# A change to a kernel

A Trainium2 kernel in raw Bass. Each change is traced through the code before it is run; then its result is given, and at the end why.

## The inputs

From the reference program:

~~~python
D_MODEL = 1024
BATCH = 1
SEQ = 1024
DEPTH = 2
DEC_BATCH = 8
DEC_SEQ = 16
PAST_LEN = 2048
CHUNK = 64
N_MIXERS = 2
N_RWKV = (DEPTH + 1) // 2
N_ATT = DEPTH // 2
HEAD_DIM = 64
N_HEADS = D_MODEL // HEAD_DIM
RWKV_HEAD = 64
RWKV_HEADS = D_MODEL // RWKV_HEAD
DECAY_LORA = 64
ICLR_LORA = 64
VRES_LORA = 32
GATE_LORA = 160
LEFT_CHUNKS = 8
ATT_WINDOW = LEFT_CHUNKS * CHUNK
REL_MAX_PAST = 256
REL_SIZE = REL_MAX_PAST + CHUNK
D_FF = -(-8 * D_MODEL // (3 * 256)) * 256
RMS_EPS = 1e-6
LNX_EPS = 64e-5
NEG_INF = -1e30
kernel_name = "rwkv7_chunkband_hybrid_stream_step"
_drawn_inputs = setup_inputs
def setup_inputs(seed: int = 0) -> dict:
    key = jax.random.key(seed)
    ks = iter(jax.random.split(key, 48))
    f32 = jnp.float32
    def nrm(shape, scale):
        return scale * jax.random.normal(next(ks), shape, f32)
    def unif(shape, lo, hi):
        return jax.random.uniform(next(ks), shape, f32, minval=lo, maxval=hi)
    D, H, N = D_MODEL, RWKV_HEADS, RWKV_HEAD
    W = min(ATT_WINDOW, PAST_LEN)
    nv = max(N_RWKV - 1, 0)
    return {
        "x_prompt": nrm((BATCH, SEQ, D), 1.0),
        "x_sample": nrm((DEC_BATCH, DEC_SEQ, D), 1.0),
        "state_wkv": nrm((N_RWKV, DEC_BATCH, H, N, N), 0.2),
        "state_shift": nrm((N_RWKV, DEC_BATCH, D), 1.0),
        "cache_k": nrm((N_ATT, DEC_BATCH, W, N_HEADS, HEAD_DIM), 1.0),
        "cache_v": nrm((N_ATT, DEC_BATCH, W, N_HEADS, HEAD_DIM), 1.0),
        "norm_mix": 1.0 + nrm((DEPTH, D), 0.05),
        "norm_ffn": 1.0 + nrm((DEPTH, D), 0.05),
        "norm_final": 1.0 + nrm((D,), 0.05),
        "rwkv_mu": unif((N_RWKV, 6, D), 0.0, 1.0),
        "rwkv_w_rkv": nrm((N_RWKV, 3, D, D), D ** -0.5),
        "rwkv_w_out": nrm((N_RWKV, D, D), D ** -0.5),
        "rwkv_decay_w0": unif((N_RWKV, D), -6.0, 0.0),
        "rwkv_decay_w1": nrm((N_RWKV, D, DECAY_LORA), D ** -0.5),
        "rwkv_decay_w2": nrm((N_RWKV, DECAY_LORA, D), 0.1 * DECAY_LORA ** -0.5),
        "rwkv_iclr_a0": nrm((N_RWKV, D), 0.5),
        "rwkv_iclr_a1": nrm((N_RWKV, D, ICLR_LORA), D ** -0.5),
        "rwkv_iclr_a2": nrm((N_RWKV, ICLR_LORA, D), 0.1 * ICLR_LORA ** -0.5),
        "rwkv_vres_v0": nrm((nv, D), 0.5),
        "rwkv_vres_v1": nrm((nv, D, VRES_LORA), D ** -0.5),
        "rwkv_vres_v2": nrm((nv, VRES_LORA, D), 0.1 * VRES_LORA ** -0.5),
        "rwkv_gate_g1": nrm((N_RWKV, D, GATE_LORA), D ** -0.5),
        "rwkv_gate_g2": nrm((N_RWKV, GATE_LORA, D), GATE_LORA ** -0.5),
        "rwkv_k_k": 0.85 + nrm((N_RWKV, D), 0.05),
        "rwkv_k_a": 1.0 + nrm((N_RWKV, D), 0.05),
        "rwkv_r_k": nrm((N_RWKV, H, N), 0.1),
        "rwkv_lnx_w": 1.0 + nrm((N_RWKV, D), 0.05),
        "rwkv_lnx_b": nrm((N_RWKV, D), 0.02),
        "attn_w_qkv": nrm((N_ATT, D, 3 * D), D ** -0.5),
        "attn_w_out": nrm((N_ATT, D, D), D ** -0.5),
        "attn_rel_bias": nrm((N_ATT, N_HEADS, REL_SIZE), 0.5),
        "ffn_w_gu": nrm((DEPTH, D, 2 * D_FF), D ** -0.5),
        "ffn_w_down": nrm((DEPTH, D_FF, D), D_FF ** -0.5),
    }
def setup_inputs(seed=0):
    import zlib
    import numpy as np
    out = dict(_drawn_inputs(seed))
    spreads = {}
    factors = {'rwkv_decay_w1': 8.0, 'rwkv_decay_w2': 8.0, 'rwkv_lnx_b': 4.777}
    for name, (base, spread) in spreads.items():
        noise = np.random.default_rng([zlib.crc32(name.encode()), seed]).standard_normal(out[name].shape)
        drawn = base * np.exp(spread * noise) if base else spread * noise
        out[name] = __import__('jax').numpy.asarray(drawn.astype(out[name].dtype))
    for name, factor in factors.items():
        out[name] = (out[name] * factor).astype(out[name].dtype)
    return out
~~~

## The kernel

This version passes the check below. Parts that the changes do not touch are left out, as marked.

~~~python
from contextlib import ExitStack
import numpy as np
import concourse.bass as bass
from concourse import mybir
F32 = mybir.dt.float32
F32R = mybir.dt.float32r
ALU = mybir.AluOpType
ACT = mybir.ActivationFunctionType
AX = mybir.AxisListType
P = 128
D = 1024
KB = D // P
# ... lines 13 to 16 left out
DFF = 2816
HB = DFF // P
HD = 64
PAIRS = D // P
# ... lines 21 to 38 left out
class Chain:
    def __init__(self, eng, sem, turn=0, per=0, start=0):
        self.eng, self.sem, self.base, self.per, self.n = eng, sem, turn * per + start, per, 0
    def link(self, ins):
        self.n += 1
        ins.then_inc(self.sem, 1)
        self.eng.wait_ge(self.sem, self.base + self.n)
    def mark(self, ins):
        self.n += 1
        ins.then_inc(self.sem, 1)
    def gather(self):
        self.eng.wait_ge(self.sem, self.base + self.n)
    def close(self, what):
        assert self.n == self.per, f"{what}: {self.n} links a turn, not {self.per}"
# ... lines 53 to 57 left out
def split_weight(pool, mem, u, chain, n=1024):
# ... lines 59 to 63 left out
    s.w_split = sem("w_split")
    s.tile_done = sem("tile_done")
    s.pool_chain = sem("pool_chain")
# ... lines 67 to 78 left out
    def sem(name):
        held.append(nc.alloc_semaphore(f"{name}_{phase}"))
        return held[-1]
# ... lines 82 to 86 left out
class ThirdNorm:
    def __init__(self, mem, sem, gain, statistics, output, h_ready, banks):
        self.mem, self.gain, self.statistics, self.output = mem, VEC[gain], statistics, output
# ... lines 90 to 93 left out
    def cols(self, t):
# ... lines 95 to 106 left out
        j, mem = self.statistics.index(t), self.mem
# ... lines 108 to 116 left out
        j, mem = self.statistics.index(t), self.mem
# ... lines 118 to 122 left out
        j, mem = self.statistics.index(t), self.mem
# ... lines 124 to 133 left out
        mem, j = self.mem, self.output.index(t)
# ... lines 135 to 143 left out
        mem, j = self.mem, self.output.index(t)
# ... lines 145 to 155 left out
        mem, n = self.mem, KB * self.output.index(t) + k
# ... lines 157 to 159 left out
    def split(self, dve, t, after=None):
# ... lines 161 to 171 left out
        self.mem, self.tiles = mem, tiles
# ... lines 173 to 175 left out
        mem, norm = self.mem, self.norm
# ... lines 177 to 235 left out
        mem, norm = self.mem, self.norm
# ... lines 237 to 268 left out
def front_phase(nc, t, mem, o):
# ... lines 270 to 275 left out
    with ExitStack() as ctx:
        sem = phase_semaphores(nc, ctx, "front")
# ... lines 278 to 280 left out
        pool_chain, ident_ready, scaled_rows, eps_ready = sem("first_chain"), sem("ident_ready"), sem("scaled_rows"), sem("eps_ready")
# ... lines 282 to 369 left out
        def _(pool):
            chain = Chain(pool, pool_chain)
# ... lines 372 to 395 left out
            for j, (mu, blocks, what) in enumerate(MIXED):
                n0 = FIRST[j]
                if what in RKV:
                    with pool.Fori(0, 4) as i:
                        chain = Chain(pool, s.pool_chain, n0 - 2 + 2 * i, 1)
# ... lines 401 to 406 left out
                else:
                    chain = Chain(pool, s.pool_chain, n0 - 2, 1)
# ... lines 409 to 591 left out
        def _(dve):
# ... lines 593 to 638 left out
            for j, (mu, blocks, what) in enumerate(MIXED):
# ... lines 640 to 645 left out
                def lo(k):
                    dve.wait_ge(hi_done, 2 * (KB * j + k) + 2)
                    dve.tensor_tensor(mixed[1][:, k, 0:TP], mem.mt2[:, k % 2, 0:TP], mixed[0][:, k, 0:TP].bitcast(F32), ALU.subtract)
                    dve.tensor_tensor(mixed[1][:, k, TP:T].rearrange("p (b t) -> p b t", b=NS), streams(mem.mt2[:, k % 2, :]),
                                      mixed[0][:, k, TP:T].bitcast(F32).rearrange("p (b t) -> p b t", b=NS), ALU.subtract).then_inc(lo_done, 1)
# ... lines 651 to 683 left out
    m.cols = cut(256).rearrange("p (b c) -> p b c", b=4)
    m.m4 = cut(4)
    assert at == NCONST
def recurrence_constants(pool, sem, ap):
# ... lines 688 to 690 left out
    c = Chain(pool, sem)
# ... lines 692 to 697 left out
        c.link(pool.affine_select(out=v, in_=v, compare_op=ALU.is_ge, fill=0.0, base=0, pattern=[[-width, n], [0, width]], channel_multiplier=1))
        c.link(pool.affine_select(out=v, in_=v, compare_op=ALU.is_ge, fill=0.0, base=width - 1, pattern=[[width, n], [0, width]], channel_multiplier=-1))
# ... lines 700 to 707 left out
        c.link(pool.affine_select(out=m.eye[lo:hi], in_=m.eye[lo:hi], compare_op=ALU.is_equal, fill=0.0, base=0, pattern=[[-1, 64]], channel_multiplier=1))
# ... lines 709 to 718 left out
        c.link(pool.affine_select(out=v, in_=v, compare_op=ALU.is_ge, fill=0.0, base=0, pattern=[[-TS, 4]], channel_multiplier=1))
        c.link(pool.affine_select(out=v, in_=v, compare_op=ALU.is_ge, fill=0.0, base=TS - 1, pattern=[[TS, 4]], channel_multiplier=-1))
# ... lines 721 to 733 left out
    m.before, m.upto = m.sg, m.cum
# ... lines 735 to 784 left out
    for n, key in enumerate(first[2:]):
# ... lines 786 to 799 left out
    for key in out:
        if key[0] in PIECES:
# ... lines 802 to 811 left out
def recurrence_phase(nc, t, mem, o):
    m = recurrence_areas(mem)
    with ExitStack() as ctx:
        sem = phase_semaphores(nc, ctx, "scan")
# ... lines 816 to 818 left out
        dve_chain, pool_chain, lora_zero, oka_ready = sem("dve_chain"), sem("pool_chain"), sem("lora_zero"), sem("oka_ready")
# ... lines 820 to 857 left out
        def _(sp):
            def load_keys(q):
# ... lines 860 to 862 left out
                cols = slice(q * P, (q + 1) * P)
                if q:
                    sp.dma_start(m.k, mem.rkv_dram[1, cols, :]).then_inc(k_in, 16)
                sp.dma_start(m.lw[0:64, :], t["rwkv_decay_w2"][0][:, cols]).then_inc(lw_in, 16)
                sp.dma_start(m.lw[64:128, :], t["rwkv_iclr_a2"][0][:, cols]).then_inc(lw_in, 16)
                if not q:
                    sp.dma_start(m.k, mem.rkv_dram[1, cols, :]).then_inc(k_in, 16)
            def load(q):
# ... lines 871 to 874 left out
                cols = slice(q * P, (q + 1) * P)
                for n, (j, dst) in enumerate(((0, m.r), (2, m.v))):
                    for c in range(3):
                        if q and n + c:
                            sp.wait_ge(rv_in, 16 * (6 * q + 3 * n + c))
                        sp.dma_start(third(dst, c), third(mem.rkv_dram[j, cols, :], c)).then_inc(rv_in, 16)
            def gate_weights(p):
                if p:
                    sp.wait_ge(post_done, p)
                cols = slice(p * P, (p + 1) * P)
                sp.dma_start(m.lg[:, 0, :], t["rwkv_gate_g2"][0][0:P, cols]).then_inc(lg_in, 16)
                sp.dma_start(m.lg[96:128, 1, :], t["rwkv_gate_g2"][0][P:P + 32, cols]).then_inc(lg_in, 16)
# ... lines 887 to 924 left out
        def _(pool):
            pool.wait_ge(consts, 16)
            chain = Chain(pool, pool_chain)
            for what, pr, arg in ITEMS_ORDER:
# ... lines 929 to 953 left out
                elif what == "am":
# ... lines 955 to 957 left out
                    for q in range(2):
                        ins = pool.tensor_tensor(m.am[:, q, :, :], spread(m.ar[:, e, GROUPS[NG - 1][0] + q, 64:128], 4), m.cols, ALU.mult)
# ... lines 960 to 1219 left out
        def _(act):
            for key in ITEMS_ORDER:
# ... lines 1222 to 1241 left out
                elif what == "decays":
# ... lines 1243 to 1254 left out
                    act.copy(m.pc[:, e, 16:24], m.upto[:, TP:T].rearrange("p (n c) -> p n c", c=TS)[:, :, TS - 1]).then_inc(pc_ready, 1)
# ... lines 1256 to 1264 left out
                elif what == "center":
# ... lines 1266 to 1268 left out
                    act.copy(third(m.post2, arg), pb[:, 0:CW]).then_inc(piece_free[b], 1)
                elif what == "form":
# ... lines 1271 to 1279 left out
                    act.copy(tm[:, 0:64], bank[:, FORM_D, 0:64]).then_inc(tm_ready, 1)
                elif what == "invert" and arg[2] == 0:
# ... lines 1282 to 1284 left out
                    act.copy(m.q[:, 0:G, :], bank[:, MX, 0:G * 64].rearrange("p (q c) -> p q c", q=G)).then_inc(q_ready, 1)
                elif what == "init":
# ... lines 1287 to 1289 left out
                    act.copy(m.y[:, gb, 0:G, :], bank[:, MY, 0:G * 64].rearrange("p (q c) -> p q c", q=G)).then_inc(y_ready, 1)
# ... lines 1291 to 1296 left out
                elif what == "fin":
                    if pr:
                        act.wait_ge(fin_stored, 32 * pr)
                    act.copy(m.sfin, pb[:, 0:64]).then_inc(piece_free[b], 1)
                    act.wait_ge(piece_free[b], n + 1)
                    act.sem_inc(fin_ready, 1)
                elif what == "s0t":
                    act.copy(m.s0t[:, 4 * arg:4 * arg + 4, :], pb[:, 0:256].rearrange("p (b c) -> p b c", b=4)).then_inc(piece_free[b], 1)
                elif what == "nst":
                    act.copy(m.s0[:, 4 * arg:4 * arg + 4, :], pb[:, 0:256].rearrange("p (b c) -> p b c", b=4)).then_inc(piece_free[b], 1)
                    act.wait_ge(piece_free[b], n + 1)
                    act.sem_inc(ns_out, 1)
                elif what == "leave":
                    c0, G = GROUPS[arg]
                    act.wait_ge(serial_done, chunks_after(pr, arg))
                    act.copy(m.out[:, c0 * CHUNK:(c0 + G) * CHUNK], bank[:, OB, 0:G * CHUNK]).then_inc(o_ready, 1)
        @block.vector
        def _(dve):
# ... lines 1315 to 1319 left out
            chain = Chain(dve, dve_chain)
            for key in ITEMS_ORDER:
# ... lines 1322 to 1327 left out
                if what == "scan":
# ... lines 1329 to 1334 left out
                    dve.tensor_tensor(m.sg, m.cum, m.sg, ALU.subtract).then_inc(lme_ready, 1)
# ... lines 1336 to 1445 left out
def project_phase(nc, t, mem):
    with ExitStack() as ctx:
        sem = phase_semaphores(nc, ctx, "project")
        row_in, hi_done, lo_done = [sem("row_in0"), sem("row_in1")], sem("hi_done"), sem("lo_done")
        h_first, h_rest, w0_high, w0_split = sem("h_first"), sem("h_rest"), sem("w0_high"), sem("w0_split")
        w_load, w_split, pool_chain = [sem("w_load0"), sem("w_load1")], sem("w_split"), sem("pool_chain")
        proj = OutProjection(mem, sem, mem.w8, "ffn0")
# ... lines 1453 to 1458 left out
        def _(sp):
            def load(n):
                if n == 2:
                    sp.wait_ge(w0_split, 1)
                elif n > 2:
                    sp.wait_ge(w_split, n - 2)
# ... lines 1465 to 1483 left out
        def _(pool):
            chain = Chain(pool, pool_chain)
            for n, (high, low) in enumerate(targets):
# ... lines 1487 to 1492 left out
                pool.tensor_tensor(low, mem.stage[:, n % 2, :], high.bitcast(F32), ALU.subtract).then_inc(w_split, 1)
            proj.pool(pool)
        @block.tensor
        def _(pe):
            proj.tensor(pe, lambda m: pe.wait_ge(w_split, m) if m else pe.wait_ge(w0_split, 1), lambda k: pe.wait_ge(lo_done, k + 1))
        @block.scalar
        def _(act):
            act.wait_ge(mem.last_gated, 16)
            act.wait_ge(w_load[0], 16)
            act.copy(targets[0][0], mem.stage[:, 0, :]).then_inc(w0_high, 1)
            for k in range(KB):
                act.wait_ge(row_in[k % 2], 16 * (k // 2) + 16)
                act.copy(mem.xs[:, 0, k, :], mem.grow[:, k % 2, :]).then_inc(hi_done, 1)
            proj.scalar(act)
        @block.vector
        def _(dve):
            dve.wait_ge(w0_high, 1)
            dve.tensor_tensor(targets[0][1], mem.stage[:, 0, :], targets[0][0].bitcast(F32), ALU.subtract).then_inc(w0_split, 1)
            for k in range(KB):
                dve.wait_ge(hi_done, k + 1)
                dve.tensor_tensor(mem.xs[:, 1, k, :], mem.grow[:, k % 2, :], mem.xs[:, 0, k, :].bitcast(F32), ALU.subtract).then_inc(lo_done, 1)
# ... lines 1514 to 1555 left out
        self.mem, self.o = mem, o
# ... lines 1557 to 1577 left out
        mem, (i, half) = self.mem, divmod(u, 2)
# ... lines 1579 to 1597 left out
        mem, (i, half) = self.mem, divmod(u, 2)
# ... lines 1599 to 1608 left out
        mem, norm = self.mem, self.norm
# ... lines 1610 to 1641 left out
        mem, o = self.mem, self.o
# ... lines 1643 to 1649 left out
def ffn_phase(nc, t, mem, o, layer):
# ... lines 1651 to 1653 left out
    with ExitStack() as ctx:
        sem = phase_semaphores(nc, ctx, f"ffn_{layer}")
# ... lines 1656 to 1669 left out
        after = TailNorm(mem, sem, h_done) if layer == 0 else FinalNorm(mem, sem, h_done, o)
# ... lines 1671 to 1694 left out
        def _(sp):
            def load_gu(slot, b):
                cols = bass.ds(b * P + (DFF if slot in (A21, A22) else 0), P)
                sp.dma_start(mem.raw[:, slot, :].rearrange("p (k m) -> p k m", k=4),
                             gu[:, 4 * (slot % 2):4 * (slot % 2) + 4, cols]).then_inc(raw_in[slot], 16)
            def load_down(q, b):
                sp.dma_start(mem.raw[:, DW + q, :], down[bass.ds(b * P, P), 512 * q:512 * q + 512]).then_inc(raw_in[DW + q], 16)
# ... lines 1702 to 1722 left out
            if layer == 0:
                wqkv = t["attn_w_qkv"][0].rearrange("(k p) m -> p k m", p=P)
                for j, u in ((1, 1), (0, 0)):
                    sp.wait_ge(u_lo, 8 * TURNS - (1 if j else 0))
                    sp.dma_start(mem.raw[:, 2 * j:2 * j + 2, :].rearrange("p s (k m) -> p (s k) m", k=4), wqkv[:, :, u * D:u * D + P]).then_inc(next_in[j], 16)
# ... lines 1728 to 1730 left out
        def _(pool):
            def sums(g):
                hold(pool, pool_passed, raw_in[A21], 16 * g)
                hold(pool, pool_passed, raw_in[A22], 16 * g)
                pool.tensor_tensor(mem.sums[:, 0, :], mem.raw[:, A21, :], mem.raw[:, A22, :], ALU.add).then_inc(sum_ready, 1)
                hold(pool, pool_passed, raw_in[A11], 16 * g)
                hold(pool, pool_passed, sum_ready, 4 * g - 3)
                pool.tensor_tensor(mem.sums[:, 1, :], mem.sums[:, 0, :], mem.raw[:, A11, :], ALU.subtract).then_inc(sum_ready, 1)
            def third_sum(g):
                hold(pool, pool_passed, u_lo, 8 * g - 7)
                pool.tensor_tensor(mem.raw[:, A11, :], mem.raw[:, A11, :], mem.raw[:, A21, :], ALU.subtract).then_inc(sum_ready, 1)
            def fourth_sum(g):
                hold(pool, pool_passed, u_lo, 8 * g - 4)
                pool.tensor_tensor(mem.raw[:, A12, :], mem.raw[:, A12, :], mem.sums[:, 1, :], ALU.subtract).then_inc(sum_ready, 1)
            def low(i, g):
                hold(pool, pool_passed, u_hi, 8 * g - 8 + i)
                w = unit(i)
                pool.tensor_tensor(w[:, 1, :], UNIT_SOURCE[i], w[:, 0, :].bitcast(F32), ALU.subtract).then_inc(u_lo, 1)
            def low_down(q, g, to=None):
                hold(pool, pool_passed, d_hi, 2 * g - 1 + q)
                w = unit_d(q) if to is None else to
                pool.tensor_tensor(w[:, 1, :], mem.raw[:, DW + q, :], w[:, 0, :].bitcast(F32), ALU.subtract).then_inc(d_lo, 1)
            def low_first(n):
# ... lines 1754 to 1756 left out
                pool.tensor_tensor(w[:, 1, :], UNIT_SOURCE[i], w[:, 0, :].bitcast(F32), ALU.subtract).then_inc(u_lo, 1)
# ... lines 1758 to 1795 left out
            if layer == 0:
                chain = Chain(pool, next_hi)
                for n, (j, free) in enumerate(((1, 8 * TURNS - 1), (0, 8 * TURNS))):
# ... lines 1799 to 1804 left out
                    pool.tensor_tensor(w[:, 1, :], frm, w[:, 0, :].bitcast(F32), ALU.subtract).then_inc(next_split, 1)
# ... lines 1806 to 1948 left out
        def _(act):
            def high(i, g, used):
# ... lines 1951 to 1956 left out
                act.copy(unit(i)[:, 0, :], UNIT_SOURCE[i]).then_inc(u_hi, 1)
            def high_down(q, g, to=None):
                act.wait_ge(raw_in[DW + q], 16 * g)
                w = unit_d(q) if to is None else to
                act.copy(w[:, 0, :], mem.raw[:, DW + q, :]).then_inc(d_hi, 1)
            def high_first(n, used):
# ... lines 1963 to 1969 left out
                act.copy(mem.ring[:, U_AT[at]][:, 0, :], UNIT_SOURCE[i]).then_inc(u_hi, 1)
            def high_x(n, values, operand):
                act.wait_ge(tf_ready, n)
                act.copy(operand[0], values).then_inc(t_hi, 1)
            def high_outer(g):
# ... lines 1975 to 1977 left out
                act.copy(outer(mem.hid[:, 0, :]), outer(hf)).then_inc(hh_ready, 1)
            def high_inner(g):
# ... lines 1980 to 1982 left out
                act.copy(third(mem.hid[:, 0, :], 1), third(hf, 1)).then_inc(hh_ready, 1)
            def turn(g, last):
                act.wait_ge(u_done, 8 * g - 7)
                act.wait_ge(h1_ready, g)
                act.copy(s1, bank(SA)).then_inc(s1_ready, 1)
# ... lines 1988 to 2005 left out
                else:
# ... lines 2007 to 2010 left out
                    act.copy(third(mem.hid_last[:, 0, :], 0), third(hf, 0)).then_inc(last_hi, 1)
                    act.wait_ge(h3_ready, g + 1)
                    act.copy(third(mem.hid_last[:, 0, :], 2), third(hf, 2)).then_inc(last_hi, 1)
# ... lines 2014 to 2016 left out
                    act.copy(third(mem.hid_last[:, 0, :], 1), third(hf, 1)).then_inc(last_hi, 1)
            def first_turn():
# ... lines 2019 to 2026 left out
                act.copy(mem.hid[:, 0, 0:2 * CW], hf[:, 0:2 * CW]).then_inc(hh_ready, 1)
                high_x(2, T1F, T1)
                act.wait_ge(h3_ready, 1)
                act.copy(third(mem.hid[:, 0, :], 2), third(hf, 2)).then_inc(hh_ready, 1)
# ... lines 2031 to 2033 left out
                act.copy(s1, bank(SA)).then_inc(s1_ready, 1)
# ... lines 2035 to 2048 left out
                high(1, 2, 4)
                high_outer(1)
                high(2, 2, 8)
                high_inner(1)
                high(3, 2, 6)
                high(4, 2, 7)
# ... lines 2055 to 2068 left out
        def _(dve):
# ... lines 2070 to 2072 left out
            def low_hidden(g, n, take):
                dve.wait_ge(hh_ready, 2 * g + n)
                dve.tensor_tensor(take(mem.hid[:, 1, :]), take(hf), take(mem.hid[:, 0, :]).bitcast(F32), ALU.subtract).then_inc(hid_part, 1)
# ... lines 2076 to 2089 left out
            def end(g, add, last):
# ... lines 2091 to 2098 left out
                if last:
                    for n, c in enumerate((0, 2)):
                        dve.wait_ge(last_hi, n + 1)
                        dve.tensor_tensor(third(mem.hid_last[:, 1, :], c), third(hf, c), third(mem.hid_last[:, 0, :], c).bitcast(F32), ALU.subtract).then_inc(last_lo, 1)
# ... lines 2103 to 2110 left out
                if last:
                    dve.wait_ge(last_hi, 3)
                    dve.tensor_tensor(third(mem.hid_last[:, 1, :], 1), third(hf, 1), third(mem.hid_last[:, 0, :], 1).bitcast(F32), ALU.subtract).then_inc(last_lo, 1)
                else:
                    dve.wait_ge(hh_ready, 2 * g + 2)
                    dve.tensor_tensor(third(mem.hid[:, 1, :], 1), third(hf, 1), third(mem.hid[:, 0, :], 1).bitcast(F32), ALU.subtract).then_inc(hid_ready, 1)
            def value(operand, to):
                dve.tensor_tensor(to, operand[0].bitcast(F32), operand[1].bitcast(F32), ALU.add).then_inc(xf_ready, 1)
            def low_x(n, values, operand):
                dve.wait_ge(t_hi, n)
                dve.tensor_tensor(operand[1], values, operand[0].bitcast(F32), ALU.subtract).then_inc(t_lo, 1)
            def first_turn():
# ... lines 2123 to 2129 left out
                dve.tensor_tensor(T3F, T3F, T1F, ALU.subtract).then_inc(tf_ready, 1)
                dve.wait_ge(xf_ready, 3)
                dve.wait_ge(tf_ready, 1)
                dve.tensor_tensor(T1F, T1F, T2F, ALU.subtract).then_inc(tf_ready, 1)
# ... lines 2134 to 2139 left out
                dve.tensor_tensor(mem.hid[:, 1, :], hf, mem.hid[:, 0, :].bitcast(F32), ALU.subtract).then_inc(hid_ready, 1)
# ... lines 2141 to 2143 left out
                dve.tensor_tensor(T4F, T4F, T2F, ALU.subtract).then_inc(tf_ready, 1)
# ... lines 2145 to 2185 left out
QKV_TILES = 3 * PAIRS
# ... lines 2187 to 2189 left out
    what, i = item(N)
# ... lines 2191 to 2201 left out
def gemm_fill(p):
    out = []
    for u in range(3):
        n = 3 * p + u
        out.append([("LW", n + 1)])
        for c in range(3):
            for k in range(KB):
                unit = [("G", p, u, c, k)]
                if k in (2, 6) and c < 2:
                    unit.append(("W", n + 1, 2 * c + k // 4))
# ... lines 2212 to 2218 left out
def tail_fill():
    out = [[("S", k)] for k in range(PAIRS - 1)]
    out[0].insert(0, ("LW", QKV_TILES + 1))
    for q in range(4):
        out[q].append(("W", QKV_TILES + 1, q))
    out[4].append(("LW", QKV_TILES + 2))
# ... lines 2225 to 2243 left out
def attention_order():
    out = [("LW", 2), ("HS", 0), ("LBT", 0), ("LBS", 0), ("LCV", 0, 0), ("LCK", 0), ("LCK", 1)]
    out += [("W", 2, q) for q in range(4)]
    for c in range(3):
        out += [("Q0", c)] + [("G", 0, 1, c, k) for k in range(KB)]
    rest = gemm_fill(0)
    out += [key for unit in rest for key in unit if key[0] != "LW" or key[1] > 2
            if not (key[0] == "G" and key[2] < 2) and not (key[0] == "W" and key[1] < 3)]
# ... lines 2252 to 2273 left out
    N = NI * PAIRS
    out += slot(N, [], []) + [("D", N - 1), ("S", PAIRS - 1)]
    for n in range(QKV_TILES + 2, QKV_TILES + KB + 2):
        if n + 1 < QKV_TILES + KB + 2:
            out.append(("LW", n + 1))
        out += [("W", n, q) for q in range(4)]
    out.append(("P", 0))
    units = {}
    for key in out:
        if key[0] in ("T", "V", "D"):
            units[key] = (len(units) % 2, len(units) // 2)
    return out, units
ATTENTION_ORDER, TURN_UNIT = attention_order()
def gemm_unit(p, u, c):
    i = 3 * (u - 1) + c if p == 0 else 6 + 9 * (p - 1) + 3 * u + c
    return i % 2, i // 2
def attention_phase(nc, t, mem, o):
# ... lines 2291 to 2296 stand in the diff
        q0_done, q0_ready = sem("q0_done"), sem("q0_ready")
        g_done, g_free = [sem("g_done6"), sem("g_done7")], [sem("g_free6"), sem("g_free7")]
        turn_done, turn_free = [sem("turn_done4"), sem("turn_done5")], [sem("turn_free4"), sem("turn_free5")]
        qs_ready, kc_ready, sc_done, sm_ready, ex_ready = (sem(x) for x in ("qs_ready", "kc_ready", "sc_done", "sm_ready", "ex_ready"))
        r_ready, na_ready, np_ready, spr_ready = sem("r_ready"), sem("na_ready"), sem("np_ready"), sem("spr_ready")
        pt_ready, pv_done, o_ready, back_ready = sem("pt_ready"), sem("pv_done"), sem("o_ready"), sem("back_ready")
        oh_ready, ol_ready, kout_ready = sem("oh_ready"), sem("ol_ready"), sem("kout_ready")
        norm = ThirdNorm(mem, sem, "mix1", (2,), (1, 2), lambda t, k: None, {1: 3, 2: 3, "sums": 2})
        proj = OutProjection(mem, lambda x: sem("out_" + x), mem.w8, "ffn1")
# ... lines 2306 to 2316 left out
        for key in ATTENTION_ORDER:
# ... lines 2318 to 2320 left out
        def tile_used(eng, n):
            if n == 0:
                eng.wait_ge(q0_done, 3)
            elif n < QKV_TILES:
                b, i = gemm_unit(n // 3, n % 3, 2)
                eng.wait_ge(g_done[b], i + 1)
        def items_left(eng):
            eng.wait_ge(pv_done, NI * PAIRS)
            eng.wait_ge(back_ready, 2 * PAIRS)
            eng.wait_ge(kv_out, 160 * PAIRS)
        def in_b(n):
            return QKV_TILES + 2 < n < QKV_TILES + KB and n % 2 == 1
        def raw(n):
            return mem.stage_b if in_b(n) else mem.stage
        def loaded(n):
            same = sum(in_b(x) == in_b(n) for x in range(2, n + 1))
            return (w_load_b if in_b(n) else w_load), 16 * same
# ... lines 2338 to 2350 left out
        def _(sp):
            for key in ATTENTION_ORDER:
                what, a = key[0], key[1]
                if what == "LW":
                    n = a
                    if n < QKV_TILES + 3 or n == QKV_TILES + KB + 1:
                        if n > 2:
                            sp.wait_ge(w_split, 4 * n)
                    else:
                        sp.wait_ge(w_split, 4 * n - 4)
                    if in_b(n):
                        items_left(sp)
                    if n < QKV_TILES:
                        src = wqkv[:, :, (n // 3) * P + (n % 3) * D:(n // 3 + 1) * P + (n % 3) * D]
                    elif n < QKV_TILES + KB:
                        src = w_out[:, :, (n - QKV_TILES) * P:(n - QKV_TILES + 1) * P]
                    else:
                        j = n - QKV_TILES - KB
                        src = gu1[:, :, j * DFF:j * DFF + P]
                    sp.dma_start(raw(n).rearrange("p (k m) -> p k m", k=KB), src).then_inc(loaded(n)[0], 16)
# ... lines 2371 to 2396 left out
                elif what == "SKV":
                    cols = slice(a * P, (a + 1) * P)
# ... lines 2399 to 2407 left out
                    sp.dma_start(o["v_p"][0, 0].rearrange("(a k) h d -> k a (h d)", k=P)[:, :, cols], values[:, 0:4, :]).then_inc(kv_out, 16)
                    sp.dma_start(o["v_s"][0].rearrange("b t h d -> (b t) (h d)")[:, cols], values[:, 4, :]).then_inc(kv_out, 16)
                elif what == "S" and a == PAIRS - 1:
                    h = mem.h_dram.rearrange("p (k n) -> p k n", k=KB)
                    sp.wait_ge(h_stored, 16)
                    sp.wait_ge(ol_ready, PAIRS - 1)
                    sp.dma_start(mem.H[:, 0:PAIRS - 1, :], h[:, 0:PAIRS - 1, :]).then_inc(h_in, 16)
# ... lines 2415 to 2444 stand in the diff
                v = mem.smask[:, e, :].rearrange("p (b t) -> p b t", b=NS)
                c.link(pool.affine_select(out=v, in_=v, compare_op=ALU.is_ge, fill=0.0, base=128 * e, pattern=[[-32, NS], [0, TS]], channel_multiplier=1))
                c.link(pool.affine_select(out=v, in_=v, compare_op=ALU.is_ge, fill=0.0, base=31 - 128 * e, pattern=[[32, NS], [0, TS]], channel_multiplier=-1))
            pool.memset(mem.qs[:, :, :], 0.0).then_inc(consts, 1)
            for key in ATTENTION_ORDER:
# ... lines 2450 to 2456 stand in the diff
                    w = score_width(N)
                    pr = mem.pr[:, N % 2, 1, 0:w]
                    pool.wait_ge(r_ready, N + 1)
                    pool.tensor_scalar(pr, pr, mem.rinv[:, N % 2, 1:2], None, ALU.mult).then_inc(np_ready, 1)
        @block.tensor
        def _(pe):
            for key in ATTENTION_ORDER:
# ... lines 2464 to 2469 left out
                if what == "Q0":
# ... lines 2471 to 2475 left out
                    for k in range(KB):
                        if c:
                            pe.wait_ge(norm.lo_done, KB * (c - 1) + k + 1)
                        for a, (w, part) in enumerate(PASSES):
                            last = pe.matmul(ps[:, c, 0:CW], mem.wsplit[:, 0, w, k * P:(k + 1) * P], mem.xs[:, part, k, c * CW:(c + 1) * CW],
# ... lines 2481 to 2484 left out
                elif what == "G":
                    p, u, c, k = key[1:]
                    b, i = gemm_unit(p, u, c)
                    if k == 0:
                        pe.wait_ge(w_split, 4 * (3 * p + u) + 4)
                        if i:
                            pe.wait_ge(g_free[b], i)
                    for a, (w, part) in enumerate(PASSES):
                        last = pe.matmul(ps[:, GEMM + b, 0:CW], mem.wsplit[:, (3 * p + u) % 2, w, k * P:(k + 1) * P],
# ... lines 2494 to 2575 left out
                elif what == "P":
# ... lines 2577 to 2580 left out
                    proj.tensor(pe, lambda m: pe.wait_ge(w_split, 4 * (QKV_TILES + m) + 4), lambda k: pe.wait_ge(ol_ready, k + 1))
        @block.scalar
        def _(act):
            norm.square(act, 2, 0)
            norm.square(act, 2, 1)
            for k in range(2, KB):
                norm.hi(act, 1, k - 2)
                norm.square(act, 2, k)
            norm.hi(act, 1, 6)
            norm.hi(act, 1, 7)
            norm.root(act, 2)
            for key in ATTENTION_ORDER:
                what, N = key[0], key[1]
# ... lines 2594 to 2600 stand in the diff
                            norm.hi(act, 2, k)
                    act.wait_ge(q0_done, c + 1)
                    act.mul(mem.q[:, 0, c * CW:(c + 1) * CW], ps[:, c, 0:CW], -HD ** -0.5).then_inc(q0_ready, 1)
                elif what == "G" and key[4] == KB - 1 and key[2] != 1:
                    p, u, c, k = key[1:]
                    b, i = gemm_unit(p, u, c)
                    act.wait_ge(g_done[b], i + 1)
                    if u == 0:
                        if p >= 2:
                            act.wait_ge(sc_done, NI * (p - 1))
                        act.mul(mem.q[:, p % 2, c * CW:(c + 1) * CW], ps[:, GEMM + b, 0:CW], -HD ** -0.5).then_inc(g_free[b], 1)
                    else:
                        if c == 2:
                            turned(act, ("V", p, 0))
                        elif p:
                            turned(act, ("V", p - 1, c if c else 2))
                        act.copy(mem.vfm[:, c % 2, :], ps[:, GEMM + b, 0:CW]).then_inc(g_free[b], 1)
                elif what == "V":
# ... lines 2619 to 2623 left out
                    act.copy(mem.vtm[:, p % 2, 3 * c:3 * c + 3, :].rearrange("p i c -> p (i c)"), tp[:, 0:CW]).then_inc(turn_free[tb], 1)
                elif what == "Q":
# ... lines 2626 to 2632 left out
                    for h, (lo, hi) in enumerate(halves):
                        act.copy(mem.qs[lo:hi, :, TS * h:TS * h + TS], mem.q[lo:hi, p % 2, TP:T].rearrange("p (b t) -> p b t", b=NS)).then_inc(qs_ready, 1)
# ... lines 2635 to 2644 left out
                elif what == "T":
# ... lines 2646 to 2656 left out
                    act.copy(to, frm).then_inc(turn_free[tb], 1)
                    act.wait_ge(turn_free[tb], ti + 1)
                    act.sem_inc(pt_ready, 1)
                elif what == "S":
                    k = N
                    if k == 0:
                        tile_used(act, QKV_TILES - 1)
                    act.wait_ge(o_ready, NI * k + NI)
                    act.wait_ge(back_ready, 2 * k + 2)
                    act.copy(mem.xs[:, 0, k, :], att_out[:, k, :]).then_inc(oh_ready, 1)
# ... lines 2667 to 2669 left out
        def _(dve):
            norm.split(dve, 1)
            norm.inverse(dve, 2)
            chain = Chain(dve, dve_chain)
            for key in ATTENTION_ORDER:
# ... lines 2675 to 2678 left out
                if what == "Q0" and N == 1:
# ... lines 2680 to 2714 left out
                elif what == "R":
# ... lines 2716 to 2718 left out
                    if n == 1:
# ... lines 2720 to 2722 left out
                        chain.link(dve.scalar_tensor_tensor(pr[:, SPAN:BAND].rearrange("p (b t) -> p b t", b=NS - 1), spread(pr[:, CACHE:SPAN], NS - 1),
# ... lines 2724 to 2737 left out
                elif what == "D":
# ... lines 2739 to 2741 left out
                    for h, (lo, hi) in enumerate(halves):
                        ins = dve.tensor_copy(att_out[lo:hi, p, TP + 64 * e:TP + 64 * e + 64].rearrange("p (b t) -> p b t", b=4),
                                              tp[lo:hi, 0:P].rearrange("p (b h t) -> p b h t", b=4, h=2)[:, :, h, :])
                        if h == 0:
                            ins.then_inc(dve_chain, 1)
                            chain.n += 1
                    ins.then_inc(turn_free[tb], 1)
                    chain.gather()
                    dve.wait_ge(turn_free[tb], ti + 1)
                    dve.sem_inc(back_ready, 1)
                elif what == "S":
                    k = N
                    dve.wait_ge(oh_ready, k + 1)
                    dve.tensor_tensor(mem.xs[:, 1, k, :], att_out[:, k, :], mem.xs[:, 0, k, :].bitcast(F32), ALU.subtract).then_inc(ol_ready, 1)
# ... lines 2756 to 2769 left out
    mem = Memory()
# ... lines 2771 to 2773 left out
        mem.ident = sb(ctx, "ident", [P, P])
        mem.ones = sb(ctx, "ones", [P, P])
        mem.headones = sb(ctx, "headones", [P, P])
        mem.vec = sb(ctx, "vec", [P, KB, NROW])
        mem.omu = sb(ctx, "omu", [P, KB, 6])
        mem.ps = ctx.enter_context(nc.psum_tensor("ps", [P, 8, 512], F32))
        mem.h_dram = nc.dram_tensor("h_scratch", (P, KB * T), F32, kind="Internal").ap()
        mem.gated_dram = nc.dram_tensor("gated_scratch", (D, T), F32, kind="Internal").ap()
        mem.rkv_dram = nc.dram_tensor("rkv_scratch", (3, D, T), F32, kind="Internal").ap()
        mem.const_dram = nc.dram_tensor("const_scratch", (P, NCONST), F32, kind="Internal").ap()
        mem.ext_dram = nc.dram_tensor("bias_scratch", (16, 768), F32, kind="Internal").ap()
        mem.tab_dram = nc.dram_tensor("bias_table", (16, P, BAND), F32, kind="Internal").ap()
        mem.last_gated = nc.alloc_semaphore("last_gated")
# ... lines 2787 to 2804 left out
        mem.placed[at, n, dt] = mem.place(f"work_{at}_{n}" if dt == F32 else f"split_{at}_{n}", [P, n], dt, offset=mem.base + 4 * at)
# ... lines 2806 to 2813 left out
    mem.nsq = plain(mem, at, 2 * CW).rearrange("p (u n) -> p u n", u=2)
    mem.ntotal = plain(mem, at + 2 * CW, CW)
    mem.nt = plain(mem, at + 3 * CW, 2 * CW).rearrange("p (u n) -> p u n", u=2)
    mem.nrms = plain(mem, at + 5 * CW, 9)
def slots_memory(mem):
    mem.wsplit3 = area(mem, FFN_SLOTS, 6144).rearrange("p (u a n) -> p u a n", u=3, a=2)
def project_memory(mem):
    slots_memory(mem)
    mem.grow = plain(mem, FFN_SLOTS, 2 * T).rearrange("p (u n) -> p u n", u=2)
    mem.w8 = [(area(mem, 4096 + 2048 * m, 1024), area(mem, 4096 + 2048 * m + 1024, 1024)) for m in range(KB)]
    mem.stage = plain(mem, 20480, 2048).rearrange("p (u n) -> p u n", u=2)
    third_norm_memory(mem, 22528)
def ffn_memory(mem):
    slots_memory(mem)
    mem.ring = area(mem, FFN_SLOTS, 6144).rearrange("p (c a n) -> p c a n", c=6, a=2)
    mem.hid = area(mem, HID_AT, 2 * T).rearrange("p (a n) -> p a n", a=2)
    mem.raw = plain(mem, RAW_AT, 3072).rearrange("p (s n) -> p s n", s=6)
    mem.sums = plain(mem, SUM_AT, 1024).rearrange("p (s n) -> p s n", s=2)
    temp = plain(mem, TEMP_AT, 5 * CW)
    mem.hf, mem.s1, mem.s17 = temp[:, 0:3 * CW], temp[:, 3 * CW:4 * CW], temp[:, 4 * CW:5 * CW]
    third_norm_memory(mem, TEMP_AT)
    mem.nrms = plain(mem, NORM_AT + 5 * CW, 9)
    mem.xt = area(mem, XT_AT, 24 * CW).rearrange("p (b k n) -> p b k n", b=6, k=4)
    mem.xtf = plain(mem, XT_AT, 24 * CW).rearrange("p (b k n) -> p b k n", b=6, k=4)
    mem.hid_last = area(mem, XT_AT, 2 * T).rearrange("p (a n) -> p a n", a=2)
    mem.wsplit_next = attention_tiles(mem)
    mem.yrow = plain(mem, YROW_AT, 6 * D).rearrange("p (u n) -> p u n", u=6)
# ... lines 2841 to 2845 left out
def attention_tiles(mem):
    slots_memory(mem)
    return Tiles(mem.wsplit3[:, 0], area(mem, NEXT_AT, 2048).rearrange("p (a n) -> p a n", a=2))
def front_memory(nc, mem, sb, stack):
    at, base = 0, nc.sbuf_base
    sb(stack, "front", [P, (nc.sbuf_bytes_remaining - 64) // 4])
    def cut(name, n, dt=F32, again=None):
# ... lines 2853 to 2857 left out
    mem.xnp = cut("xnp", KB * TPAD).rearrange("p (k n) -> p k n", k=KB)
    mixed_at = at
    mem.mixed_all = cut("mixed", 2 * KB * TPAD, F32R).rearrange("p (a n) -> p a n", a=2)
    mem.xrow = cut("xrow", (T // P) * D, again=mixed_at).rearrange("p (i n) -> p i n", n=D)
    stage_at = at
    mem.stage = cut("stage_mix", 2 * D).rearrange("p (u n) -> p u n", u=2)
    mem.rows = cut("rows", D, again=stage_at + D)
    mem.wsplit = cut("wsplit_mix", 4 * D, F32R).rearrange("p (u a n) -> p u a n", u=2, a=2)
    mem.mt1 = cut("mt1", 2 * TPAD).rearrange("p (u n) -> p u n", u=2)
# ... lines 2867 to 2887 left out
def attention_memory(mem):
    slots_memory(mem)
    mem.wsplit = attention_tiles(mem)
# ... lines 2891 to 2923 left out
~~~

## The check

Each version is built for the chip and then run in the instruction-level simulator with its race detector on. The run must end, and the outputs must be finite and agree with the reference within bounds. A version can fail by a data race, a semaphore race, a deadlock, NaN or inf, wrong values, a read of memory that it has not written, or a refusal by the build. The simulator fills memory that was never written with NaN and refuses most reads of bytes that still belong to an earlier tile.

## Change 1, to the kernel above

~~~diff
--- before.py
+++ after.py
@@ -2291,6 +2291,7 @@
     with ExitStack() as ctx:
         sem = phase_semaphores(nc, ctx, "attention")
         w_load, w_load_b, w_split = sem("w_load"), sem("w_load_b"), sem("w_split")
+        w_high = sem("w_high")
         consts, cchain, pool_chain, dve_chain = sem("consts"), sem("cchain"), sem("pool_chain"), sem("dve_chain")
         h_stored, h_in, h_in7 = sem("h_stored"), sem("h_in"), sem("h_in7")
         bias_in, bs_in, ck_in, cv_in, kv_out = sem("bias_in"), sem("bs_in"), [sem("ck_in0"), sem("ck_in1")], sem("cv_in"), sem("kv_out")
@@ -2415,30 +2416,32 @@
                     sp.wait_ge(ol_ready, PAIRS)
                     sp.dma_start(mem.H[:, PAIRS - 1, :], h[:, PAIRS - 1, :]).then_inc(h_in7, 16)
             sp.wait_ge(kv_out, 160 * PAIRS)
-        def split_quarter(pool, chain, n, q):
+        def tile_parts(n, q):
             cols = slice(q * 256, (q + 1) * 256)
+            if n < QKV_TILES:
+                return mem.wsplit[:, n % 2, 0, cols], mem.wsplit[:, n % 2, 1, cols]
+            if n < QKV_TILES + KB:
+                return tuple(x[:, cols] for x in mem.w8[n - QKV_TILES])
+            return tuple(mem.wsplit3[:, n - QKV_TILES - KB + 1, x, cols] for x in range(2))
+        def high_quarter(act, n, q):
             if q == 0:
-                pool.wait_ge(*loaded(n))
+                act.wait_ge(*loaded(n))
                 if n < QKV_TILES + 2:
-                    tile_used(pool, n - 2)
+                    tile_used(act, n - 2)
                 elif n == QKV_TILES + 2:
-                    items_left(pool)
-            if n < QKV_TILES:
-                high, low = mem.wsplit[:, n % 2, 0, cols], mem.wsplit[:, n % 2, 1, cols]
-            elif n < QKV_TILES + KB:
-                high, low = (x[:, cols] for x in mem.w8[n - QKV_TILES])
-            else:
-                high, low = (mem.wsplit3[:, n - QKV_TILES - KB + 1, x, cols] for x in range(2))
-            chain.link(pool.tensor_scalar(high, raw(n)[:, cols], 1.0, None, ALU.mult))
-            pool.tensor_tensor(low, raw(n)[:, cols], high.bitcast(F32), ALU.subtract).then_inc(w_split, 1)
+                    items_left(act)
+            act.copy(tile_parts(n, q)[0], raw(n)[:, q * 256:(q + 1) * 256]).then_inc(w_high, 1)
+        def low_quarter(pool, n, q):
+            high, low = tile_parts(n, q)
+            pool.wait_ge(w_high, 4 * (n - 2) + q + 1)
+            pool.tensor_tensor(low, raw(n)[:, q * 256:(q + 1) * 256], high.bitcast(F32), ALU.subtract).then_inc(w_split, 1)
         @block.gpsimd
         def _(pool):
             pool.sem_inc(w_split, 8)
             for k in range(1, KB):
                 norm.add(pool, 2, k)
-            chain = Chain(pool, pool_chain)
             for q in range(4):
-                split_quarter(pool, chain, 2, q)
+                low_quarter(pool, 2, q)
             c = Chain(pool, cchain)
             c.link(pool.memset(mem.smask[:, :, :], 1.0))
             for e in range(2):
@@ -2450,7 +2453,7 @@
                 what, N = key[0], key[1]
                 if what == "W":
                     if N > 2:
-                        split_quarter(pool, chain, N, key[2])
+                        low_quarter(pool, N, key[2])
                 elif what == "P":
                     proj.pool(pool)
                 elif what == "R" and item(N)[0] == "band":
@@ -2594,7 +2597,9 @@
                 if key in TURN_UNIT:
                     tb, ti = TURN_UNIT[key]
                     tp = ps[:, TURN + tb, :]
-                if what == "Q0":
+                if what == "W":
+                    high_quarter(act, N, key[2])
+                elif what == "Q0":
                     c = N
                     if c == 1:
                         for k in range(KB):
~~~

### Trace

1. The diff in order.
 - Hunk 1 adds one semaphore, `w_high`.
 - Hunk 2 replaces `split_quarter` with three functions. `tile_parts` gives the high and low addresses, in `mem.wsplit`, `mem.w8` or `mem.wsplit3`. `high_quarter` runs on ScalarE, with the waits on `loaded(n)`, `tile_used` and `items_left`, and increments `w_high`. `low_quarter` runs on GpSimd, waits on `w_high` and increments `w_split`. The link on `pool_chain` goes away, and the four pre-loop calls for tile 2 become `low_quarter`.
 - Hunk 3 makes the same swap in the GpSimd loop, for N > 2.
 - Hunk 4 adds a branch to the ScalarE loop: every `W` key, with no lower limit on N, calls `high_quarter(act, N, key[2])`.

2. Hunk 1. `phase_semaphores` allocates by name, and `w_high` collides with no printed name of this phase. One more semaphore is a small growth. `pool_chain` stays allocated without a user, which harms nothing on the printed lines.

3. Operands of the new copy. `act.copy(tile_parts(n, q)[0], raw(n)[:, q * 256:(q + 1) * 256])` reads a plain F32 stage in SBUF and writes 256 F32R columns in SBUF. Both are reachable from ScalarE. For q = 3 the columns are 768 to 1023 of 1024, so nothing is out of bounds. `project_phase` makes the same kind of high part with `act.copy(targets[0][0], mem.stage[:, 0, :])`, and a scale of 1.0 on GpSimd made it before, so the value meant is the same rounded copy.

4. Counts of `w_high`. Does `4 * (n - 2) + q + 1` name the right copy? Tile 2, q = 0 waits for 1; tile 2, q = 3 for 4; tile 3, q = 0 for 5; tile QKV_TILES + KB + 1 = 33, q = 3 for 4 * 31 + 4 = 128. There are 32 tiles of four quarters, 128 copies, and ScalarE increments in queue order, as the `W` keys come in ascending order in the printed builders. The Trainium skill, in the PSUM page, states that ScalarE's queue is strict FIFO and that an increment attached to an engine instruction fires on completion. The count closes.

5. Reuse of the stage. The loader of tile n waits `w_split` at `4 * n`. With the initial 8, tile 2 brings it to 12 = 4 * 3, so tile 3 loads after tile 2's last low part. Each low part waits for its high part, so both readers of the stage are done. The low write into `mem.wsplit` also follows `tile_used` transitively, through `w_high`. No data race remains here.

6. Position of the moved waits. The old code held GpSimd on `tile_used(pool, 0)` before its loop; now ScalarE is held. Where in ScalarE's queue? `attention_order` begins `out = [("LW", 2), ("HS", 0), ("LBT", 0), ...]`, then `out += [("W", 2, q) for q in range(4)]`, and only then `for c in range(3): out += [("Q0", c)] + ...`. So ScalarE meets `W 2 0` before any `Q0` key.

7. What `W 2 0` waits for. With n = 2 and q = 0, `act.wait_ge(*loaded(2))` needs `w_load` at 16; the loader has no wait for n = 2, since `if n > 2` guards it, so that one passes. Next, 2 < QKV_TILES + 2 = 26, so `tile_used(act, 0)` runs, and its first arm is `eng.wait_ge(q0_done, 3)`. ScalarE stands until TensorE has finished all three thirds of `Q0`.

8. Can TensorE finish them without ScalarE? For c = 0 there is no `lo_done` wait in the printed loop. For c = 1 the wait is `KB * 0 + k + 1`, from 1 to 8. The matching parts are tile 1's: ScalarE issues `norm.hi(act, 1, ...)` for all eight k before its loop, and VectorE runs `norm.split(dve, 1)` before its own. For c = 2 the wait is `KB * 1 + k + 1`, from 9 to 16, the parts of tile 2, as it reads `mem.xs[:, part, k, 2 * CW:3 * CW]`.

9. Who makes tile 2's parts? The high parts come from `norm.hi(act, 2, k)`, printed in one place only: under `elif what == "Q0":`, `if c == 1:`, in ScalarE's loop. That key stands after `W 2 0` to `W 2 3` in the same in-order queue. The prologue calls `norm.hi` for tile 1 alone; for tile 2 it calls `norm.square` and `norm.root`. VectorE's `Q0` branch at N == 1 is left out; the low part needs the high part to subtract, as `ThirdNorm` is laid out.

10. Could `lo_done` reach 9 to 16 some other way? The bodies of `hi` and `split` are left out. The wait indices `KB * (c - 1) + k + 1` fix eight counts a tile over outputs `(1, 2)`, so counts 9 to 16 are tile 2's, and a passing version that met them earlier would read tile 2 unsplit. The printed lines therefore give the cycle: ScalarE waits for `q0_done` 3; TensorE's third `Q0` waits for `lo_done` 9 and on; those wait for ScalarE's `norm.hi(act, 2, k)`, behind the first wait.

11. Was the old code free of it? Yes: GpSimd held that wait, and what it owes tile 2's norm, `norm.add(pool, 2, k)`, is issued before the four quarters. ScalarE reached `Q0` unhindered.

12. Later tiles, briefly. `W 3 0` stands inside tile 2's products and waits on tile 1's last unit, which TensorE meets earlier in the list. `items_left` at tile 26 stands after the final `S` key, so ScalarE has by then issued its share. These places show no further cycle.

13. Weighing. The cycle in steps 7 to 10 uses only in-order queues and semaphore values, so it is met on every schedule, early in the phase, before any result of the moved copies can be judged. GpSimd also stands at `w_high` 1. The forecast is a hang in which `q0_done` stops at 2.

Verdict before the run: it deadlocks (chance of passing: 3 in 100).

### Result

The version deadlocked.

~~~text
DeadlockException: Deadlock detected!
simulate(): machine quiescent with 64 timeline(s) still parked — deadlock:
  core 0 I-24103: parked on SemWait { wait: SyncWait { sync_type: semaphore, id: 103, ant_name: Some("w_split_attention"), wait_mode: sem_ge_imm, wait_value: Some(12), wait_reg: None }, receive_overhead_ns: 0 }
  core 0 I-24784: parked on SemWait { wait: SyncWait { sync_type: semaphore, id: 104, ant_name: Some("w_high_attention"), wait_mode: sem_ge_imm, wait_value: Some(1), wait_reg: None }, receive_overhead_ns: 35 }
[cut]
~~~

## Trying a fix

Steps 6 to 10 found this fault. `w_high_attention` parked at 1 is GpSimd before the first copy of `W 2 0`, and `w_split_attention` at 12 fits the loader of tile 3. The repair must put tile 2's copies behind `norm.hi(act, 2, k)` and the third `Q0`.

~~~diff
--- before.py
+++ after.py
@@ -2599,5 +2599,6 @@
                     tp = ps[:, TURN + tb, :]
                 if what == "W":
-                    high_quarter(act, N, key[2])
+                    if N > 2:
+                        high_quarter(act, N, key[2])
                 elif what == "Q0":
                     c = N
@@ -2607,4 +2608,7 @@
                     act.wait_ge(q0_done, c + 1)
                     act.mul(mem.q[:, 0, c * CW:(c + 1) * CW], ps[:, c, 0:CW], -HD ** -0.5).then_inc(q0_ready, 1)
+                    if c == 2:
+                        for q in range(4):
+                            high_quarter(act, 2, q)
                 elif what == "G" and key[4] == KB - 1 and key[2] != 1:
                     p, u, c, k = key[1:]
~~~

ScalarE issues tile 2's norm parts at `Q0` 1 and already waits for `q0_done` 3 at `Q0` 2, so the four copies after it add only the load wait, which the unguarded first load meets. `w_high` still reaches 4 before tile 3 and 128 at the end. GpSimd resumes after the third `Q0`, as in the passing kernel. The remaining risk is a later cycle or an overlap in a left-out line, now that ScalarE also carries the waits of tiles 3 to 33; the list order makes that unlikely. Chance of passing: 87 in 100.

The patched version failed with a data race.

~~~text
RaceCondition: Single-core race (core 0)
WRITE(split_0_6144_20976) without proper synchronization with prior op READ(work_2048_1024_24047) which is Pool instruction #1049, but this WRITE is only synchronized with Pool instructions through #1048.
Prior Instruction I-25155 :  PL TensorTensor wait:S[w_high_attention]>=117 out=[dt.float32r@split_23808_1024_24074_set:[[1024, 128], [1, 256]]] in=[dt.float32@work_2048_1024_24047_set:[[1024, 128], [1, 256]], dt.float32@split_22784_1024_24073_set:[[1024, 128], [1, 256]]] op=AluOpType.subtract  update:S[w_split_attention]++1
Current Instruction I-32392 : ACT TensorCopy wait:S[w_load_attention]>=448 out=[dt.float32r@split_0_6144_20976_set+2048:[[6144, 128], [1, 256]]] in=[dt.float32@work_10752_1024_24051_set:[[1024, 128], [1, 256]]]  update:S[w_high_attention]++1
~~~

### A second try, on top of the first

The run shows the deadlock gone and a race that it hid. `w_high` 117 is `4 * (31 - 2) + 0 + 1`: GpSimd's first low part of tile 31, whose source is `stage_b`, printed as `work_2048_1024`. `w_load` 448 is 28 loads into `mem.stage`, which is tile 32 (31 tiles less 27, 29 and 31). Its first high part goes to `mem.wsplit3[:, 1, 0, 0:256]`, at 2048 of `split_0_6144`, on the same bytes. The old `split_quarter` made both on GpSimd, in order. `high_quarter` moved the write to ScalarE, and load 32 waits only for `w_split` 124, tile 30's end. Tile 31 ends at 8 + 4 * 30 = 128, so ScalarE must wait for 128 before tile 32. Tile 33's load already waits for 132. The targets of tiles 24 to 31 in `mem.w8` stay live until `P`, so they cannot share bytes with a stage that is filled again.

~~~diff
--- before.py
+++ after.py
@@ -2431,4 +2431,6 @@
                 elif n == QKV_TILES + 2:
                     items_left(act)
+                elif n == QKV_TILES + KB:
+                    act.wait_ge(w_split, 4 * n)
             act.copy(tile_parts(n, q)[0], raw(n)[:, q * 256:(q + 1) * 256]).then_inc(w_high, 1)
         def low_quarter(pool, n, q):
~~~

For tile 32 the new wait is `w_split` 128, reached when GpSimd has read all four quarters of tile 31; their high parts are issued earlier on ScalarE, so no cycle arises. Later increments of `w_split` need tile 32's `w_high`, which comes after the wait, so they cannot race with it. Each low part also waited for its high part, so ScalarE's own reads of `stage_b` are covered. What remains is an overlap in left-out layouts at tile 33 or in `proj`. Chance of passing: 90 in 100.

The patched version passed the check.

The run confirms that no deadlock or race remains in the simulator; it was not run on a chip. The patch cures both faults and keeps the split over two engines. "ScalarE must wait for 128" is too strong: quarter q of tile 32 needs only `w_split` 125 + q. Waiting for all four quarters gives up that overlap. No run tested the new wait without the tile 2 hunks.

## Why change 1 failed

The first fault's rule comes from the code plus the Trainium skill's PSUM page: ScalarE's queue is strict FIFO, so a wait holds all later work on that engine. In the kernel before the change the `tile_used` wait stood on GpSimd, after its `norm.add(pool, 2, k)`, leaving ScalarE free.

The second fault's rule: a write moved to another engine must be ordered after every earlier reader of its bytes, by a wait of its own or through waits that are already there. Before the change GpSimd read tile 31's `mem.stage_b` and then wrote tile 32's high part, with the waits of `chain.link` to order them. The wait on tile 32's load does not replace that order, since the load itself follows tile 30.

A chip would hang on the first fault too, since only in-order queues and semaphore values are involved.

The trace in hindsight. The forecast of a deadlock was right, and steps 6 to 9 decided it.

Step 5 is false in "The loader of tile n waits `w_split` at `4 * n`": tiles 27 to 32 wait for `4 * n - 4`, and tile 2 for nothing. Its "No data race remains here" is false as well. It checked who reads the stage before a load refills it, but not whether a high part's target lies on the other stage. The race at tile 32, which the deadlock hid, shows that `mem.wsplit3[:, 1]` shares bytes with `mem.stage_b`. The patched version orders the two.

To carry over. When work with its waits moves to another engine's in-order queue, check at every key where a wait lands whether the awaited event needs something that this engine issues later. Check also which order the old engine's waits gave wherever bytes are used again, for the bytes written as well as those read.
